# A change to a kernel

A Trainium2 kernel in raw Bass. Each change is traced through the code before it is run; then its result is given, and at the end why.

## The inputs

From the reference program:

~~~python
D_MODEL = 1024
BATCH = 1
SEQ = 1024
DEPTH = 1
CTX_LEN = 256
GRID_W = 64
N_MIXERS = 4
GROUP_WIDTH = D_MODEL // N_MIXERS
HEAD_DIM = 64
N_HEADS = GROUP_WIDTH // HEAD_DIM
CHUNK = 64
CONV_K = 3
GLA_GATE_RANK = 16
GLA_GATE_NORM = 16.0
RWKV_DECAY_RANK = 32
RWKV_A_RANK = 32
RWKV_G_RANK = 64
RWKV_GN_EPS = 64e-5
SSM_STATE = 128
SSM_GROUPS = 2
SSM_HPG = N_HEADS // SSM_GROUPS
SSM_XBC = GROUP_WIDTH + 2 * SSM_GROUPS * SSM_STATE
N_EXPERTS = 64
TOP_K = 8
EXPERT_DIM = 256
SHARED_DIM = 256
ROUTED_SCALE = 2.5
MOE_BLOCK = 128
RMS_EPS = 1e-6
IN_SPLITS = (
    GROUP_WIDTH, GROUP_WIDTH, GROUP_WIDTH, GROUP_WIDTH, GLA_GATE_RANK, GLA_GATE_RANK,
    GROUP_WIDTH, GROUP_WIDTH, GROUP_WIDTH, RWKV_DECAY_RANK, RWKV_DECAY_RANK, RWKV_A_RANK, RWKV_G_RANK,
    GROUP_WIDTH, SSM_XBC, N_HEADS, N_HEADS,
    3 * GROUP_WIDTH, GROUP_WIDTH, N_HEADS, N_HEADS, N_HEADS, N_HEADS,
)
IN_WIDTH = sum(IN_SPLITS)
kernel_name = "hymba_style_bidir_hybrid_moe_block"
~~~

The reference program's inputs, by name, type and shape:

~~~text
x: float32 [1, 1024, 1024]
c: float32 [1, 1024]
ctx: float32 [1, 256, 1024]
c_ctx: float32 [1024]
norm1_g: float32 [1, 1024]
norm2_g: float32 [1, 1024]
w_mod: float32 [1, 1024, 6144]
b_mod: float32 [1, 6144]
w_in: float32 [1, 1024, 4056]
w_out: float32 [1, 1024, 1024]
gla_gate_w2: float32 [1, 2, 16, 256]
gla_gate_b: float32 [1, 2, 256]
gla_norm_g: float32 [1, 256]
rwkv_w_w2: float32 [1, 2, 32, 256]
rwkv_w0: float32 [1, 2, 256]
rwkv_a_w2: float32 [1, 32, 256]
rwkv_a0: float32 [1, 256]
rwkv_g_w2: float32 [1, 64, 256]
rwkv_k_k: float32 [1, 256]
rwkv_k_a: float32 [1, 256]
rwkv_r_k: float32 [1, 4, 64]
rwkv_ln_g: float32 [1, 256]
rwkv_ln_b: float32 [1, 256]
ssm_conv_w: float32 [1, 3, 3, 768]
ssm_conv_b: float32 [1, 768]
ssm_A_log: float32 [1, 2, 4]
ssm_dt_bias: float32 [1, 2, 4]
ssm_D: float32 [1, 4]
ssm_norm_g: float32 [1, 256]
dn_conv_w: float32 [1, 3, 3, 768]
dn_A_log: float32 [1, 2, 4]
dn_dt_bias: float32 [1, 2, 4]
dn_norm_g: float32 [1, 256]
router_w: float32 [1, 1024, 64]
router_bias: float32 [1, 64]
exp_w_gate: float32 [1, 64, 1024, 256]
exp_w_up: float32 [1, 64, 1024, 256]
exp_w_down: float32 [1, 64, 256, 1024]
sh_w_gate: float32 [1, 1024, 256]
sh_w_up: float32 [1, 1024, 256]
sh_w_down: float32 [1, 256, 1024]
final_norm_g: float32 [1024]
~~~

## The kernel

This version passes the check below. Parts that the changes do not touch are left out, as marked.

~~~python
import concourse.bass as bass
from concourse import mybir
from contextlib import ExitStack
F32 = mybir.dt.float32
I32 = mybir.dt.int32
U32 = mybir.dt.uint32
ALU = mybir.AluOpType
ACT = mybir.ActivationFunctionType
AX = mybir.AxisListType
P = 128
D = 1024
KC = D // P
SEQ, CTX = 1024, 256
# ... lines 14 to 17 left out
NH, HD = 4, 64
# ... lines 19 to 22 left out
NE, TOPK, ED = 64, 8, 256
# ... lines 24 to 35 left out
class Carve:
    def __init__(self, arena, at):
        self.arena, self.at = arena, at
    def take(self, *shape):
# ... lines 40 to 47 left out
        elif len(shape) == 3:
            view = view.rearrange("p (a b c) -> p a b c", a=shape[0], b=shape[1])
        elif len(shape) == 4:
# ... lines 51 to 97 left out
def constants(nc, k, pool, made, ident_made):
# ... lines 99 to 101 left out
    for buf, value in todo:
        nc.gpsimd.memset(buf, value).then_inc(made, 1)
        n += 1
    pool.wait_ge(made, n)
    nc.gpsimd.affine_select(out=k.ident, in_=k.ident, compare_op=ALU.not_equal, fill=1.0, base=0,
                            pattern=[[-1, P]], channel_multiplier=1).then_inc(ident_made, 1)
    for buf, op, base, cm, step, fill in (
            (k.ge, ALU.is_ge, 0, -1, 1, 0.0), (k.gt, ALU.is_gt, 0, -1, 1, 0.0),
            (k.le, ALU.is_ge, 0, 1, -1, 0.0), (k.lt, ALU.is_gt, 0, 1, -1, 0.0)):
        nc.gpsimd.affine_select(out=buf, in_=buf, compare_op=op, fill=fill, base=base,
                                pattern=[[step, P]], channel_multiplier=cm).then_inc(made, 1)
        n += 1
    for b in (16, 32, 64):
        v = k.blk[b].rearrange("p (n b) -> p n b", b=b)
        nc.gpsimd.affine_select(out=v, in_=v, compare_op=ALU.is_ge, fill=0.0, base=0,
                                pattern=[[-b, P // b], [0, b]], channel_multiplier=1).then_inc(made, 1)
        n += 1
        pool.wait_ge(made, n)
        nc.gpsimd.affine_select(out=v, in_=v, compare_op=ALU.is_ge, fill=0.0, base=b - 1,
                                pattern=[[b, P // b], [0, b]], channel_multiplier=-1).then_inc(made, 1)
        n += 1
    pool.wait_ge(made, n)
    TT = nc.gpsimd.tensor_tensor
    TT(k.lvl[32], k.blk[32], k.blk[16], ALU.subtract).then_inc(made, 1)
    TT(k.lvl[64], k.blk[64], k.blk[32], ALU.subtract).then_inc(made, 1)
    TT(k.lvl[128], k.ones, k.blk[64], ALU.subtract).then_inc(made, 1)
    for d in range(2):
        incl = k.incl[d]
        TT(k.glamask[d], incl, k.blk[64], ALU.mult).then_inc(made, 1)
        TT(k.dmask[d], k.strict[d], k.blk[16], ALU.mult).then_inc(made, 1)
        TT(k.dmaskT[d], k.strictT[d], k.blk[16], ALU.mult).then_inc(made, 1)
        nc.gpsimd.tensor_scalar(k.cap[d], incl, -1.0, BIG, ALU.add, ALU.mult).then_inc(made, 1)
        nc.gpsimd.tensor_scalar(k.floor[d], k.strict[d], -1.0, -BIG, ALU.add, ALU.mult).then_inc(made, 1)
        n += 5
    n += 3
    pool.wait_ge(made, n)
    for d in range(2):
        nc.gpsimd.tensor_scalar(k.glacum[d], k.glamask[d], 1.0 / 16.0, None, ALU.mult).then_inc(made, 1)
        n += 1
    pool.wait_ge(made, n)
def front(nc, k, ctx, cr, x, ctx_in, c, c_ctx, w_mod, b_mod, norm1_g):
    sem = lambda n: ctx.semaphore(n)
    made, ident_made, zeroed = sem("constants_made"), sem("identity_made"), sem("vectors_zeroed")
# ... lines 145 to 147 left out
    sq, xn_ready, turned, out = (sem("squares_summed"), sem("xn_ready"), sem("x_turned"),
# ... lines 149 to 151 left out
    W = cr.take(2, KC, D)
    X = cr.take(NT, D)
    R = cr.take(512)
# ... lines 155 to 165 left out
    with nc.Block() as block:
        @block.gpsimd
        def _(pool):
            nc.gpsimd.memset(sc, 0.0).then_inc(zeroed, 1)
            constants(nc, k, pool, made, ident_made)
# ... lines 171 to 183 left out
        def _(act):
# ... lines 185 to 193 left out
            for g, (j, a, b) in enumerate(groups):
                for c_ in range(KC // 2):
                    act.wait_ge(turned, g * KC + c_ + 1)
# ... lines 197 to 200 left out
        def _(pe):
# ... lines 202 to 214 left out
            for g, (j, a, b) in enumerate(groups):
# ... lines 216 to 218 left out
                for c_ in range(KC):
# ... lines 220 to 224 left out
                    last.then_inc(turned, 1)
        @block.vector
        def _(dve):
# ... lines 228 to 251 left out
            for g, (j, a, b) in enumerate(groups):
                for c_ in range(KC // 2, KC):
                    dve.wait_ge(turned, g * KC + c_ + 1)
# ... lines 255 to 260 left out
class LateModulation:
# ... lines 262 to 295 left out
    def leave(self, act):
        act.wait_ge(self.used, KC)
        self.nc.scalar.copy(self.R, self.k.ps[0][:, :]).then_inc(self.rows_out, 1)
def gla(nc, k, ctx, cr, w_in, gate_w2, gate_b, norm_g, y_dram, c, w_mod, b_mod, norm2_g):
# ... lines 300 to 310 left out
    S, SM, tmp, tmp2 = cr.take(2, 2, 2 * HD), cr.take(2, 2, HD), cr.take(2, 2, HD), cr.take(2, 2, HD)
    glT, W2 = cr.take(TOK), cr.take(2 * GW)
    CH, DS = cr.take(4 * NT), cr.take(2 * GW)
    WG, low_end = cr.take(KC, 32), cr.at
    W = W0, cr.take(KC, 2 * GW)
# ... lines 316 to 318 left out
    SQ, GS, Y = (post.take(XT, GW) for _ in range(3))
# ... lines 320 to 329 left out
    turned, vec_in = sem("mod_columns"), sem("mod_vectors_loaded")
# ... lines 331 to 345 left out
    score, update, masked, state, result, result_out, vch = (sem("scores"), sem("updates"), sem("masked"), sem("state"),
                                                             sem("result"), sem("result_out"), sem("dve_chain"))
# ... lines 348 to 356 left out
    def product(p):
        g, t = p // NT, p % NT
        width = 2 * GW if t >= CT else GW
        at = GW if (g == 0 and t < CT) else 0
        return g, t, slice(at, at + width), slice(g * 2 * GW + at, g * 2 * GW + at + width), width
    with nc.Block() as block:
# ... lines 363 to 385 left out
        def _(pe):
# ... lines 387 to 421 left out
            for p in range(NPROD):
                g, t, ws, _to, width = product(p)
# ... lines 424 to 435 left out
                elif p < NT + NT // 2:
                    for n in range(2):
                        chunk_sums(2 * (p - NT) + n)
                elif p == NT + NT // 2:
# ... lines 440 to 449 left out
            def turn(i, d):
                pe.wait_ge(scaled, 2 * i + d + 1)
                for n in range(4):
                    last = nc.tensor.transpose(pt[d][:, n * P:(n + 1) * P], QK[:, i % 2, d, n * P:(n + 1) * P],
                                               k.ident)
                last.then_inc(qk_turned, 1)
# ... lines 456 to 493 left out
            for i in range(NT):
# ... lines 495 to 501 left out
                for d in range(2):
                    if live(i + 1):
                        turn(i + 1, d)
# ... lines 505 to 507 left out
        def _(act):
# ... lines 509 to 515 left out
            for p in range(NPROD):
                _g, t, _ws, to, width = product(p)
                if p % 2 == 0:
                    act.wait_ge(done, p + 1)
                    nc.scalar.copy(QKVG[:, t, to], k.ps[p % 4][:, 0:width]).then_inc(out[0], 1)
# ... lines 521 to 537 left out
            for i in range(NT):
                if i + 2 < NT:
                    exponents(i + 2)
                if live(i + 1):
                    for d in range(2):
                        act.wait_ge(qk_turned, 2 * (i + 1 - CT) + d + 1)
                        turned = pt[d].rearrange("p (n m) -> p n m", n=4)
                        to = QT[:, (i + 1) % 2, d].rearrange("p (h m) -> p h m", h=NH)
                        nc.scalar.copy(KT[:, (i + 1) % 2, d].rearrange("p (n m) -> p n m", n=2), turned[:, 2:4])
                        nc.scalar.copy(to[0:HD, 0::2], turned[0:HD, 0:2])
                        nc.scalar.copy(to[HD:P, 1::2], turned[HD:P, 0:2]).then_inc(turned_out, 1)
        @block.vector
        def _(dve):
# ... lines 551 to 572 left out
            for p in range(NPROD):
                _g, t, _ws, to, width = product(p)
# ... lines 575 to 629 left out
    with nc.Block() as block:
# ... lines 631 to 643 left out
        def _(pe):
# ... lines 645 to 648 left out
            last.then_inc(turned, 1)
# ... lines 650 to 655 left out
        def _(dve):
# ... lines 657 to 668 left out
            dve.wait_ge(turned, 1)
# ... lines 670 to 677 left out
def mamba(nc, k, ctx, cr, w_in, conv_w, conv_b, a_log, dt_bias, d_skip, norm_g, y_dram, c, w_mod, b_mod):
    sem = lambda n: ctx.semaphore("ssm_" + n)
    C = cr.take(6, TOK)
    T = cr.take(NT, 4 * P)
# ... lines 682 to 684 left out
    U = cr.take(6, TOK)
    DTT, ID4, WDT = cr.take(TOK), cr.take(2 * NH), cr.take(KC, 32)
    W = [cr.take(KC, 384), cr.take(KC, 384)]
# ... lines 688 to 709 left out
    with nc.Block() as block:
# ... lines 711 to 725 left out
        def _(pe):
# ... lines 727 to 733 left out
            def turn(t):
                if t == 0:
                    pe.wait_ge(csilu, 4)
                    pe.wait_ge(taps_out, 1)
                    pe.wait_ge(v_ready, 1)
                if t >= 4:
                    pe.wait_ge(t_out, t - 3)
                for m in range(4):
                    last = nc.tensor.transpose(k.ps[4 + t % 4][:, m * P:(m + 1) * P], C[:, m, t * P:(t + 1) * P], k.ident)
                last.then_inc(tr, 1)
            for p, (m, (a, w)) in enumerate(mains):
# ... lines 745 to 774 left out
                for t in (2 * (p - TURN_AT), 2 * (p - TURN_AT) + 1):
                    if 0 <= t < NT:
                        turn(t)
        @block.scalar
        def _(act):
            def leave(lo, hi):
                for p in range(lo, hi):
                    m, (a, w) = mains[p]
                    act.wait_ge(done, p + 1)
                    if m < 6:
                        nc.scalar.copy(U[:, m, a:a + w], k.ps[p % 4][:, 0:w]).then_inc(out, 1)
                    else:
                        nc.scalar.copy(Z[:, a // P - CT, :], k.ps[p % 4][:, 0:GW]).then_inc(out, 1)
                    for t in (2 * (p - 1 - TURN_AT), 2 * (p - 1 - TURN_AT) + 1):
                        if 0 <= t < NT:
                            act.wait_ge(tr, t + 1)
                            nc.scalar.copy(T[:, t], k.ps[4 + t % 4][:, :]).then_inc(t_out, 1)
# ... lines 792 to 797 left out
            for n, (a, w) in enumerate(blocks):
                act.wait_ge(dt_done, n + 1)
                nc.scalar.copy(DTT[:, a:a + w], k.ps[4 + n][:, 0:w]).then_inc(dtt_out, 1)
# ... lines 801 to 850 left out
    S, tmp, tmp2 = cr.take(2, GW), cr.take(2, GW), cr.take(2, GW)
# ... lines 852 to 854 left out
    SEL = cr.take(2, P)
# ... lines 856 to 865 left out
    with nc.Block() as block:
# ... lines 867 to 881 left out
        def _(pe):
# ... lines 883 to 901 left out
            def products(i, d):
# ... lines 903 to 918 left out
                if i + 1 < NT:
                    for g in range(2):
                        c = slice(GW + g * P, GW + (g + 1) * P)
                        last = nc.tensor.matmul(k.ps[4 + d][:, c], T[:, t, c], XE[:, i % 2, d, g * P:(g + 1) * P],
# ... lines 923 to 932 left out
        def _(act):
            def decays(i):
                if i >= 2:
                    act.wait_ge(closed, step(i - 2, 1))
                for d in range(2):
                    t = tile(i, d)
                    for h in range(NH):
                        c = slice(h * HD, (h + 1) * HD)
                        last = nc.scalar.activation(XD[:, i % 2, d, c], T[:, t, c], ACT.Identity,
# ... lines 942 to 996 left out
                    capped(i + 1, 0)
                close(i, 0)
                if i + 1 < NT:
                    capped(i + 1, 1)
                    if live(i + 1):
                        mix(i + 1, 0)
                close(i, 1)
                if live(i + 1):
                    mix(i + 1, 1)
    cr = Carve(cr.arena, top)
    par_in, silu, ready, written, vch2 = (sem("post_loaded"), sem("post_silu"), sem("post_ready"), sem("post_written"),
                                          sem("post_chain"))
    gain, dsk = cr.take(GW), cr.take(NH)
    Y, SQ, GS = (cr.take(XT, GW) for _ in range(3))
    ss, rs, rt = (cr.take(XT * 2) for _ in range(3))
    with nc.Block() as block:
        @block.sync
        def _(sp):
            sp.dma_start(gain, norm_g[0:1, :].to_broadcast([P, GW])).then_inc(par_in, 16)
            sp.dma_start(dsk, d_skip[0:1, :].to_broadcast([P, NH])).then_inc(par_in, 16)
            late.load(sp, 5, KC)
            sp.wait_ge(ready, 1)
            write_out(sp, Y, y_dram, 1, written)
        @block.scalar
        def _(act):
            late.silu(act)
            nc.scalar.activation(GS, Z, ACT.Silu).then_inc(silu, 1)
            late.leave(act)
        @block.tensor
        def _(pe):
            late.products(pe, lambda w, h: w[:, h * 512:(h + 1) * 512])
            pe.wait_ge(picks, 4)
            pe.wait_ge(late.rows_out, 1)
            for n in range(2):
                r = slice(64 * n, 64 * n + 64)
                for h in range(2):
                    last = nc.tensor.matmul(k.ps[1 + 2 * n + h][:, :], SEL[r, h], late.R[r, :], start=True, stop=True)
            last.then_inc(spread, 1)
        @block.vector
        def _(dve):
            chain = Chain(dve, vch2)
            dve.wait_ge(par_in, 32)
            for h in range(NH):
                c = slice(h * HD, (h + 1) * HD)
                last = nc.vector.scalar_tensor_tensor(Y[:, :, c], T[:, CT:, c], dsk[:, h:h + 1], O[:, 0, :, c],
                                                      ALU.mult, ALU.add)
            chain(last)
            chain(nc.vector.tensor_tensor(Y, Y, O[:, 1], ALU.add))
            dve.wait_ge(silu, 1)
            chain(nc.vector.tensor_tensor(Y, Y, GS, ALU.mult))
            chain(nc.vector.tensor_tensor(SQ, Y, Y, ALU.mult))
            groups = lambda b: b.rearrange("p t (g n) -> p (t g) n", g=2)
            chain(nc.vector.tensor_reduce(ss, groups(SQ), AX.X, ALU.add))
            chain(nc.vector.tensor_scalar(ss, ss, 1.0 / P, RMS_EPS, ALU.mult, ALU.add))
            rsqrt(nc, chain, ss, rs, rt)
            chain(nc.vector.tensor_tensor(groups(Y), groups(Y), over(rs, P), ALU.mult))
            nc.vector.tensor_tensor(Y, Y, each(gain, XT), ALU.mult).then_inc(ready, 1)
            dve.wait_ge(gates_b, 32)
            dve.wait_ge(spread, 1)
            for n in range(2):
                for h in range(2):
                    g = k.gate[n][:, h * 512:(h + 1) * 512]
                    nc.vector.tensor_tensor(g, g, k.ps[1 + 2 * n + h][:, :], ALU.add)
def half(n):
    return slice(HD * n, HD * n + HD)
def chunk(step, d):
    return step if d == 0 else (2 * CT - 1 - step if step < 2 * CT else 2 * NT + 2 * CT - 1 - step)
class Halves:
    def __init__(self, nc, k, cr):
        self.strict, self.causal = cr.take(2, HD), cr.take(2, HD)
        self.b16, self.l32, self.l64, self.ident = (cr.take(HD) for _ in range(4))
    def build(self, nc, k, chain):
        for a in range(2):
            r = half(a)
            for d in range(2):
                nc.vector.tensor_scalar(self.strict[r, d], k.strict[d][r, r], -1.0, BIG, ALU.add, ALU.mult)
                nc.vector.tensor_copy(self.causal[r, d], k.cap[d][r, r])
            nc.vector.tensor_copy(self.b16[r], k.blk[16][r, r])
            nc.vector.tensor_copy(self.l32[r], k.lvl[32][r, r])
            nc.vector.tensor_copy(self.l64[r], k.lvl[64][r, r])
            last = nc.vector.tensor_copy(self.ident[r], k.ident[r, r])
            chain(last)
class Solve:
    NPE, NACT, NDVE = 10, 5, 11
    PE_AT = {"square": 1, "y2": 2, "fourth": 3, "y4": 4, "eighth": 5, "y8": 6, "t32": 7, "y32": 8, "t64": 9, "y64": 10}
    ACT_AT = {"square": 1, "fourth": 2, "eighth": 3, "t32": 4, "t64": 5}
    DVE_AT = {"turned": 1, "y1": 2, "square_turned": 3, "y2": 4, "fourth_turned": 5, "y4": 6, "y8": 7, "y8_turned": 8,
              "y32": 9, "y32_turned": 10, "y64": 11}
    def __init__(self, nc, sem, cr, consts, banks):
        self.nc, self.c, self.banks = nc, consts, banks
        self.N0, self.N32, self.N64, self.Y = (cr.take(2, 8, HD) for _ in range(4))
        self.M, self.N, self.X, self.T = (cr.take(8, HD) for _ in range(4))
        self.pe_s, self.act_s, self.dve_s = sem("inv_products"), sem("inv_act_copies"), sem("inv_dve_results")
    def pe_done(self, eng, p, what):
        eng.wait_ge(self.pe_s, p * self.NPE + self.PE_AT[what])
    def act_done(self, eng, p, what):
        eng.wait_ge(self.act_s, p * self.NACT + self.ACT_AT[what])
    def dve_done(self, eng, p, what):
        eng.wait_ge(self.dve_s, p * self.NDVE + self.DVE_AT[what])
    def product(self, bank, lhsT, rhs):
        for x in range(8):
            for a in range(2):
                r = half(a)
                last = self.nc.tensor.matmul(self.banks[bank][r, x * HD:(x + 1) * HD], lhsT[r, x], rhs[r, x],
                                             start=True, stop=True)
        last.then_inc(self.pe_s, 1)
    def tensor(self, pe, k, p):
        N0, N32, N64, Y = (b[:, p % 2] for b in (self.N0, self.N32, self.N64, self.Y))
        if k == 1:
            self.dve_done(pe, p, "turned")
            self.product(0, self.M, N0)
        elif k == 2:
            self.act_done(pe, p, "square")
            self.dve_done(pe, p, "y1")
            self.product(2, self.N, Y)
            self.dve_done(pe, p, "square_turned")
            self.product(0, self.M, self.N)
        elif k == 3:
            self.act_done(pe, p, "fourth")
            self.dve_done(pe, p, "y2")
            self.product(2, self.N, Y)
            self.dve_done(pe, p, "fourth_turned")
            self.product(0, self.M, self.N)
        elif k == 4:
            self.act_done(pe, p, "eighth")
            self.dve_done(pe, p, "y4")
            self.product(2, self.N, Y)
        elif k == 5:
            self.dve_done(pe, p, "y8")
            self.product(1, N32, Y)
        elif k == 6:
            self.act_done(pe, p, "t32")
            self.dve_done(pe, p, "y8_turned")
            self.product(2, self.X, self.T)
        elif k == 7:
            self.dve_done(pe, p, "y32")
            self.product(1, N64, Y)
        elif k == 8:
            self.act_done(pe, p, "t64")
            self.dve_done(pe, p, "y32_turned")
            self.product(2, self.X, self.T)
    def scalar(self, act, k, p):
        made = {1: "square", 2: "fourth", 3: "eighth", 5: "t32", 7: "t64"}
        if k not in made:
            return
        self.pe_done(act, p, made[k])
        b = [bank[:, :].rearrange("p (x j) -> p x j", x=8) for bank in self.banks]
        dst, src = (self.N, b[0]) if k <= 3 else (self.T, b[1])
        self.nc.scalar.copy(dst, src).then_inc(self.act_s, 1)
    def vector(self, dve, k, p):
# ... lines 1147 to 1152 stand in the diff
            self.nc.vector.tensor_tensor(Y, Y, self.banks[2].rearrange("p (x j) -> p x j", x=8),
                                         ALU.add).then_inc(self.dve_s, 1)
        if k == 0:
            turn(self.M, self.N0[:, p % 2])
# ... lines 1157 to 1169 stand in the diff
            add("y8", "y4")
        elif k == 5:
            self.dve_done(dve, p, "y8")
            turn(self.X, Y)
        elif k == 6:
            add("y32", "y8")
            self.dve_done(dve, p, "y32")
            turn(self.X, Y)
        elif k == 8:
            add("y64", "y32")
def convolved(nc, chain, U, C, WC, cts, n_ct, lo):
    grid = lambda buf, ct: buf[:, ct, CTX:].rearrange("p (r c) -> p r c", c=GRID)
    for ct in cts:
        last = nc.vector.tensor_scalar(C[:, ct, lo:], U[:, ct, lo:], WC[:, 4 * n_ct + ct:4 * n_ct + ct + 1], None, ALU.mult)
    chain(last)
    for tap in (0, 1, 2, 3, 5, 6, 7, 8):
        dr, dc = tap // 3 - 1, tap % 3 - 1
        r0, r1 = max(0, -dr), ROWS - max(0, dr)
        c0, c1 = max(0, -dc), GRID - max(0, dc)
        for ct in cts:
            w = WC[:, tap * n_ct + ct:tap * n_ct + ct + 1]
            o = grid(C, ct)[:, r0:r1, c0:c1]
            last = nc.vector.scalar_tensor_tensor(o, grid(U, ct)[:, r0 + dr:r1 + dr, c0 + dc:c1 + dc], w, o,
                                                  ALU.mult, ALU.add)
            if dr == 0 and lo == 0:
                a, b = max(0, -dc), CTX - max(0, dc)
                o = C[:, ct, a:b]
                last = nc.vector.scalar_tensor_tensor(o, U[:, ct, a + dc:b + dc], w, o, ALU.mult, ALU.add)
        if tap < 8:
            chain(last)
    return last
NCH = 2 * NT
def deltanet(nc, k, ctx, cr, w_in, conv_w, a_log, dt_bias, norm_g, yT_dram):
    sem = lambda n: ctx.semaphore("dn_" + n)
    hv = heads
    H = Halves(nc, k, cr)
    C, ZT = cr.take(6, TOK), cr.take(2, TOK)
    TKV = cr.take(NCH, 4, HD)
    BETA, G, TOT, LK, LQ = cr.take(NCH, 2, 2), cr.take(NCH, 2, 2), cr.take(NCH, 2, 2), cr.take(NCH, 2), cr.take(NCH, 2)
    A1, B, Q, CA, CQ, CK, GL = (cr.take(NCH, 2, 2) for _ in range(7))
    keep = cr.at
    U = cr.take(6, TOK)
    SQ = U
    BAT, ID4, WBA = cr.take(TOK), cr.take(16), cr.take(KC, 32)
    W = [cr.take(KC, 384), cr.take(KC, 384)]
    TAPS = 54
    WR, WC = cr.take(P), cr.take(TAPS)
    RAW, V, SG, SU, SW, SL = (cr.take(NCH, 4, 2) for _ in range(6))
    GC, SS = cr.take(NCH, 2, 2), cr.take(2, NCH, 2)
    par, bias, al = cr.take(2, 2 * NH), cr.take(2, 2), cr.take(2, 2)
    view = w_in[0].rearrange("(p c) n -> p c n", c=KC)
    ba_in, qk_in, kv_in, z_in, taps_in, par_in = (sem("ba_w_loaded"), [sem(f"qk_w_{c}_loaded") for c in range(KC // 2)],
                                                  sem("kv_w_loaded"), sem("z_w_loaded"), sem("taps_loaded"),
                                                  sem("rates_loaded"))
    pad, id4, ba_done, bat_out, qk_used, done, out = (sem("ba_w_padded"), sem("stacked_identity"), sem("ba_done"),
                                                      sem("ba_out"), sem("qk_w_used"), sem("product_done"),
                                                      sem("product_out"))
    taps_turned, taps_out, acc, silu, ach, vch = (sem("taps_turned"), sem("taps_out"), sem("conv_sum_done"),
                                                  sem("conv_silu_done"), sem("rates_act_chain"), sem("rates_chain"))
    sq, small, grams = sem("squares"), sem("gates_turned"), sem("norms_summed")
    raw, u_rdy, e_rdy, w_rdy, l_rdy, gc_rdy, cum, cum_out, cols, tr = (
        sem("gates_raw"), sem("abs_ready"), sem("exp_ready"), sem("one_plus_ready"), sem("ln_ready"),
        sem("decays_ready"), sem("cumulated"), sem("cumulated_out"), sem("columns_ready"), sem("chunks_turned"))
    t_out = [sem("chunks_out_by_act"), sem("chunks_out_by_dve")]
    eal, lnk = sem("exp_a"), sem("norm_logs")
    blocks = [(0, 512), (512, 512), (1024, 256)]
    late = [(CTX, 512), (CTX + 512, 512)]
    mains = [(m, span) for m in range(8) for span in (blocks if 2 <= m < 6 else late)]
    ends = [max(p for p, (m, _s) in enumerate(mains) if m <= 2 * pair + 1) + 1 for pair in range(3)]
    RAW_AT, TAPS_AT, CUM_AT, Q_AT, K_AT, TURN_AT = 0, 1, 3, 10, 14, 17
    with nc.Block() as block:
        @block.sync
        def _(sp):
            sp.wait_ge(pad, 1)
            sp.dma_start(WBA[:, :, 0:16], view[:, :, D_BA:D_BA + 16]).then_inc(ba_in, 16)
            for c in range(KC // 2):
                cs = slice(2 * c, 2 * c + 2)
                sp.dma_start(W[0][:, cs], view[:, cs, D_QKV:D_QKV + 384]).then_inc(qk_in[c], 16)
            sp.dma_start(WR[0:TAPS, :], conv_w.rearrange("a kh kw (ct p) -> (a kh kw ct) p", p=P)).then_inc(taps_in, 16)
            sp.dma_start(par[:, 0], dt_bias.rearrange("a d h -> a (d h)").to_broadcast([P, 2 * NH])).then_inc(par_in, 16)
# ... lines 1250 to 1254 left out
        def _(pe):
# ... lines 1256 to 1262 left out
            def norms(pair):
                pe.wait_ge(sq, pair + 1)
                for m in (2 * pair, 2 * pair + 1):
                    for n in range(NCH):
                        src = SQ[:, m, n * HD:(n + 1) * HD] if pair == 1 or n * HD >= CTX else SQ[:, m, CTX:CTX + HD]
                        for a in range(2):
                            at = (pair * NCH + n) * 2 + m % 2
                            last = nc.tensor.matmul(k.ps[7][half(a), at:at + 1], src[half(a)], k.ones[half(a), 0:1],
# ... lines 1271 to 1345 left out
        def _(act):
            chain = Chain(act, ach)
            def leave(lo, hi):
                for p in range(lo, hi):
                    m, (a, w) = mains[p]
                    act.wait_ge(done, p + 1)
                    dst = U[:, m, a:a + w] if m < 6 else ZT[:, m - 6, a:a + w]
                    nc.scalar.copy(dst, k.ps[p % 4][:, 0:w]).then_inc(out, 1)
# ... lines 1354 to 1363 left out
            for n, (a, w) in enumerate(blocks):
                act.wait_ge(ba_done, n + 1)
                nc.scalar.copy(BAT[:, a:a + w], k.ps[4 + n][:, 0:w]).then_inc(bat_out, 1)
# ... lines 1367 to 1387 left out
            for n in (0, 2, 4):
                act.wait_ge(tr, n + 1)
                nc.scalar.copy(*turned_to(n)).then_inc(t_out[0], 1)
            leave(len(mains) - 1, len(mains))
            gated(2)
            for n in (6, 8):
                act.wait_ge(tr, n + 1)
                nc.scalar.copy(*turned_to(n)).then_inc(t_out[0], 1)
# ... lines 1396 to 1469 left out
    S, t1, t2, RHS, UU, TQ = (cr.take(4, HD) for _ in range(6))
# ... lines 1471 to 1483 left out
    with nc.Block() as block:
        @block.tensor
        def _(pe):
# ... lines 1487 to 1540 left out
            def solve(p, u):
                s = 2 * p + u
                if u == 0:
                    inv.dve_done(pe, p, "y64")
# ... lines 1545 to 1580 left out
        def _(pool):
            TT = nc.gpsimd.tensor_tensor
            def terms(dst, cols, masks, p, done):
                for d in range(2):
                    for u in range(2):
                        c = chunk(2 * p + u, d)
                        x = d * 4 + u * 2
                        last = TT(dst[:, x:x + 2], over(cols[:, c, d], HD), each(masks[:, d], 2), ALU.add)
                last.then_inc(done, 1)
            def gram_k(p):
# ... lines 1591 to 1593 left out
                if p >= 2:
                    inv.pe_done(pool, p - 2, "t64")
                pool.wait_ge(n_rdy, p + 1)
                TT(inv.N0[:, p % 2], NF, each(H.b16, 8), ALU.mult)
# ... lines 1598 to 1617 left out
        def _(act):
# ... lines 1619 to 1626 left out
            def solve(p, u):
                s = 2 * p + u
                act.wait_ge(us, s + 1)
                nc.scalar.copy(UU.rearrange("p x j -> p (x j)"), b_u[:, 0:GW]).then_inc(uu, 1)
# ... lines 1631 to 1633 left out
        def _(dve):
# ... lines 1635 to 1655 left out
            def scaled(dst, src, cols, s):
                for d in range(2):
                    last = TT(dst[:, 2 * d:2 * d + 2], src[:, 2 * d:2 * d + 2], over(cols[:, chunk(s, d), d], HD),
# ... lines 1659 to 1719 left out
def turned_out(nc, k, ctx, cr, name, O, GZ, norm_g, yT_dram):
    sem = lambda n: ctx.semaphore(name + "_post_" + n)
    gain_in, ready, tr, yr, written, vch = (sem("gain_loaded"), sem("normed"), sem("turned"), sem("y_ready"),
                                            sem("written"), sem("chain"))
    gain = cr.take(2)
    SQ, ON = cr.take(2 * XT, 2, HD), cr.take(2 * XT, 2, HD)
# ... lines 1726 to 1767 left out
def rwkv(nc, k, ctx, cr, low, w_in, w_w2, w0, a_w2, a0, g_w2, k_k, k_a, r_k, ln_g, ln_b, yT_dram, w_out, WO):
# ... lines 1769 to 1772 left out
    SIG = cr.take(4, TOK)
    CUM = cr.take(4, TOK)
    W = [Carve(cr.arena, cr.at - 4 * TOK).take(KC, 384)]
# ... lines 1776 to 1781 left out
    KZ, KB, TV = cr.take(2, TOK), cr.take(2, TOK), cr.take(NCH, 2, HD)
# ... lines 1783 to 1788 left out
    SQ = cr.take(2, TOK)
    R, K, V = RKV[:, 0:2], RKV[:, 2:4], RKV[:, 4:6]
# ... lines 1791 to 1806 left out
    bank = lambda p: k.ps[(p + 3) % 4]
    K_DONE, V_DONE, GATED = 6, 12, 9
    SQUARES, NORMS, ROOTS, TURNS = 7, 9, 10, 12
    with nc.Block() as block:
        @block.sync
        def _(sp):
# ... lines 1813 to 1822 left out
            for g in range(6):
                src = w0[0:1, g // 2] if g < 4 else a0
                sp.dma_start(bias[:, g:g + 1], src[0:1, (g % 2) * P:(g % 2 + 1) * P].rearrange("a p -> p a")).then_inc(
# ... lines 1826 to 1906 left out
        def _(act):
# ... lines 1908 to 1914 left out
            for p, (m, to, (a, w)) in enumerate(mains):
                act.wait_ge(done, p + 1)
                nc.scalar.copy(RKV[:, to, a:a + w], bank(p)[:, 0:w]).then_inc(out, 1)
                for n in (2 * p, 2 * p + 1):
                    if n < len(jobs):
                        (g, b), (ja, jw) = jobs[n], blocks[jobs[n][1]]
                        act.wait_ge(mm, n + 1)
                        dst = SIG[:, g, ja:ja + jw] if g < 4 else KB[:, g - 4, ja:ja + jw]
                        nc.scalar.activation(dst, k.ps[4 + n % 4][:, 0:jw], ACT.Sigmoid,
# ... lines 1924 to 1940 left out
                for n in (2 * (p - TURNS - 1), 2 * (p - TURNS - 1) + 1):
                    if 0 <= n < 4:
                        act.wait_ge(tr, n + 1)
                        nc.scalar.copy(TV[:, 4 * n:4 * n + 4], k.ps[6 + n % 2][:, :].rearrange(
                            "p (c q j) -> p c q j", c=4, q=2)).then_inc(tv_out, 1)
            act.wait_ge(tr, 5)
            nc.scalar.copy(TV[:, 16:20], k.ps[6][:, :].rearrange("p (c q j) -> p c q j", c=4, q=2)).then_inc(tv_out, 1)
# ... lines 1948 to 2004 left out
    S, t1 = (lo.take(4, HD) for _ in range(2))
# ... lines 2006 to 2013 left out
    t_ps, tb, rs, rhs, us, uu, outs, moved, o_done, och = (
        sem("turned"), sem("turned_out"), sem("right_sides"), sem("right_sides_out"), sem("u_ready"), sem("u_copied"),
# ... lines 2016 to 2025 left out
    with nc.Block() as block:
        @block.tensor
        def _(pe):
# ... lines 2029 to 2047 left out
            def gram_t(p):
# ... lines 2049 to 2051 left out
                for src, bank in ((BS, b_a), (KS, b_b)):
                    for x in range(8):
                        for a in range(2):
                            r = half(a)
                            last = nc.tensor.matmul(bank[r, x * HD:(x + 1) * HD], src[r, x], H.ident[r], start=True,
# ... lines 2057 to 2090 left out
            def solve(p, u):
                s = 2 * p + u
                if u == 0:
                    inv.dve_done(pe, p, "y64")
# ... lines 2095 to 2127 left out
        def _(pool):
            def gram_k(p):
                if p >= 2:
                    inv.pe_done(pool, p - 2, "t64")
                pool.wait_ge(n_rdy, p + 1)
                TT = nc.gpsimd.tensor_tensor
                TT(inv.N0[:, p % 2], NF, each(H.b16, 8), ALU.mult)
# ... lines 2135 to 2138 left out
        def _(act):
            def prepare(p):
                if p >= 1:
                    act.wait_ge(ready, p)
                for d in range(2):
                    t = toks(p, d)
                    src = lambda b: b[:, 2 * d:2 * d + 2, t]
                    nc.scalar.activation(wide(E[:, 0], d), src(EXC), ACT.Exp, scale=DECAY)
                    nc.scalar.activation(wide(E[:, 1], d), src(INC), ACT.Exp, scale=-DECAY)
                    last = nc.scalar.activation(wide(E[:, 2], d), src(INC), ACT.Exp, scale=DECAY)
                last.then_inc(expd, 1)
            def gram_t(p):
                act.wait_ge(t_ps, p + 1)
                nc.scalar.copy(TB[:, p % 2], x8(b_a[:, :]))
                nc.scalar.copy(TK[:, p % 2], x8(b_b[:, :])).then_inc(tb, 1)
            def right(p, u):
                s = 2 * p + u
                act.wait_ge(rs, s + 1)
                nc.scalar.copy(RHS.rearrange("p x j -> p (x j)"), b_u[:, 0:GW]).then_inc(rhs, 1)
            def solve(p, u):
                s = 2 * p + u
                act.wait_ge(us, s + 1)
                nc.scalar.copy(UU.rearrange("p x j -> p (x j)"), b_u[:, GW:]).then_inc(uu, 1)
            weave_wide(PAIRS, lambda stage, p: inv.scalar(act, stage, p), prepare, None, None, gram_t, right, solve, None)
        @block.vector
        def _(dve):
# ... lines 2165 to 2179 left out
            def masked(dst, bank, mask):
                dxj = lambda b: b.rearrange("p (d x) j -> p d x j", d=2)
                return TT(dxj(dst), dxj(x8(bank[:, :])), mask.unsqueeze(2).to_broadcast([P, 2, 4, HD]), ALU.mult)
# ... lines 2183 to 2220 left out
    SQ, ON = cr.take(2 * XT, 2, HD), cr.take(2 * XT, 2, HD)
    mu, ms, rs_, rt = (cr.take(2 * XT * 2) for _ in range(4))
    RK, YT = cr.take(2, SEQ), cr.take(2, SEQ)
# ... lines 2224 to 2233 left out
    with nc.Block() as block:
# ... lines 2235 to 2246 left out
        def _(act):
            for n in range(4):
                q, c = quarter(n)
                act.wait_ge(gate, n + 1)
                nc.scalar.copy(GT[:, q, c], k.ps[n % 2][:, :]).then_inc(g_out, 1)
# ... lines 2252 to 2310 left out
def weave_wide(pairs, inv, prepare, gram_k, gram_q, gram_t, right, solve, result):
# ... lines 2312 to 2314 left out
    for p in range(-1, pairs + 1):
        for what, arg in order:
# ... lines 2317 to 2321 left out
            elif what is inv:
                if 0 <= p < pairs:
                    what(arg, p)
            elif p >= 1:
                what(p - 1, arg)
def mixed_out(nc, k, ctx, cr, x, W, y_dram, yT_dram, xn_dram, X1, HT):
# ... lines 2328 to 2343 left out
    with nc.Block() as block:
# ... lines 2345 to 2367 left out
        def _(pe):
            def turn(t):
                pe.wait_ge(y_in[t % 2], 16 * (t // 2 + 1))
                if t >= 1:
                    pe.wait_ge(ya, t)
                    pe.wait_ge(yd, t)
                for c in range(KY):
                    last = nc.tensor.transpose(ps[c // 2][:, (c % 2) * P:(c % 2 + 1) * P],
                                               Y[:, t % 2, c * P:(c + 1) * P], k.ident)
                last.then_inc(yt, 1)
            turn(0)
            for t in range(XT + 1):
                if t + 1 < XT:
                    turn(t + 1)
# ... lines 2382 to 2406 left out
        def _(act):
            def turned(t):
# ... lines 2409 to 2411 left out
                nc.scalar.copy(YT[:, t % 2, 0:256], ps[0][:, 0:256]).then_inc(ya, 1)
            turned(0)
            for t in range(XT + 1):
                if t + 1 < XT:
                    turned(t + 1)
# ... lines 2417 to 2429 left out
        def _(dve):
            chain = Chain(dve, vch)
            def turned(t):
# ... lines 2433 to 2436 left out
            turned(0)
            for t in range(XT + 1):
                if t + 1 < XT:
                    turned(t + 1)
# ... lines 2441 to 2462 left out
def shared_and_route(nc, k, ctx, cr, HT, router_w, router_b, wg, wu, wd, X1, base_dram, DST, WK, TAB, LAST,
# ... lines 2464 to 2476 left out
    T = cr.take(2, 512)
# ... lines 2478 to 2481 left out
    M, W, RK, DS, R, SEL, RNK, TOT = (cr.take(XT, NE) for _ in range(8))
# ... lines 2483 to 2493 left out
    flat = lambda b: b.rearrange("p t e -> p (t e)")
    kc = lambda w: w.rearrange("(p c) n -> p c n", c=KC)
    ps = k.ps
    with nc.Block() as block:
# ... lines 2498 to 2518 left out
        def _(pe):
# ... lines 2520 to 2540 left out
            nc.tensor.matmul(ps[5][:, :], k.gt, flat(M), start=True, stop=True)
            nc.tensor.matmul(ps[6][:, :], k.ones, flat(M), start=True, stop=True).then_inc(cum, 1)
# ... lines 2543 to 2571 left out
        def _(act):
# ... lines 2573 to 2578 left out
            nc.scalar.copy(LT[:, 0], ps[5][:, :]).then_inc(turned_in, 1)
            act.wait_ge(half_lg, 2)
            nc.scalar.copy(LT[:, 1], ps[6][:, :]).then_inc(turned_in, 1)
# ... lines 2582 to 2592 left out
        def _(dve):
# ... lines 2594 to 2621 left out
            TT(M, RK, SB, ALU.not_equal).then_inc(m_ready, 1)
            dve.wait_ge(m_ready, 1)
            for t in range(XT):
                last = nc.vector.tensor_tensor_scan(R[:, t], ONE, M[:, t], 0.0, ALU.mult, ALU.add)
            chain(last)
            chain(TT(R, R, M, ALU.mult))
            dve.wait_ge(cum, 1)
            nc.vector.tensor_copy(flat(RNK), ps[5][:, :])
            chain(nc.vector.tensor_copy(flat(TOT), ps[6][:, :]))
# ... lines 2631 to 2657 left out
            chain(TT(W, SC, M, ALU.mult))
# ... lines 2659 to 2695 left out
            for n in range(2 * XT):
# ... lines 2697 to 2700 left out
                TT(T[:, n % 2], ps[1 + n % 4][:, :], k.gate[1][:, c], ALU.mult).then_inc(out, 1)
                dve.wait_ge(out, n + 1)
                TT(X1[:, n // 2, c], X1[:, n // 2, c], T[:, n % 2], ALU.add).then_inc(base, 1)
# ... lines 2704 to 2706 left out
        self.half = t + off // 2 if off // 2 else t
# ... lines 2708 to 2711 left out
def experts(nc, k, ctx, cr, wg, wu, wd, xn_dram, y_dram, TAB, END, IDX):
# ... lines 2713 to 2718 left out
    turned, xa, xd, half_up, up, sil = (sem("rows_turned"), sem("xT_by_act"), sem("xT_by_dve"), sem("half_up_done"),
# ... lines 2720 to 2753 left out
    with nc.Block() as block:
# ... lines 2755 to 2842 left out
        def _(pe):
            def turn(b, n=1):
                hold(pe, g_in[b.q], b.half * 16 + 16)
                if n:
                    hold(pe, xa, b.n)
                    hold(pe, xd, b.n)
                for c in range(KC):
                    last = nc.tensor.transpose(ps[c // 4][:, (c % 4) * P:(c % 4 + 1) * P], G[:, b.q, c::KC], k.ident)
                last.then_inc(turned, 1)
            def hidden(b):
# ... lines 2853 to 2858 left out
                W = WGU[:, slot, :, :, :].rearrange("p a g c n -> p (a g) c n")
# ... lines 2860 to 2879 left out
            def widen(b):
# ... lines 2881 to 2886 left out
                W = WD[:, slot, :, :].rearrange("p a f n -> p (a f) n")
# ... lines 2888 to 2900 left out
            def step(b0, b1, b3):
# ... lines 2902 to 2904 left out
                if b3 is not None:
                    turn(b3)
            turn(Turn.at(0), 0)
            turn(Turn.at(1))
            hidden(Turn.at(0))
            fold(Turn.at(0))
            turn(Turn.at(2))
# ... lines 2912 to 2918 left out
        def _(act):
            def flat_half(b):
                hold(act, turned, b.n + 1)
# ... lines 2922 to 2928 left out
            def store(b):
                hold(act, dn, b.n + 2)
                hold(act, st[b.q], b.half * 16 + 16)
                nc.scalar.copy(YB[:, b.q, 0:512], ps[6][:, :]).then_inc(ya, 1)
# ... lines 2933 to 2935 left out
            def fold(b):
                hold(act, ht, b.n + 1)
                nc.scalar.copy(HT[:, b.q], ps[4][:, 0:2 * P].rearrange("p (f n) -> p f n", f=2)).then_inc(hto, 1)
            def low(b, n=1):
# ... lines 2940 to 2943 left out
                nc.scalar.copy(copy_of(2, LOW), part_of(slot, LOW)).then_inc(lo_a, 1)
                return slot
            def high(b, slot, n=1):
                if n:
                    hold(act, up, b.n + 1)
                nc.scalar.copy(copy_of(2, HIGH), part_of(slot, HIGH)).then_inc(hi_a, 1)
# ... lines 2950 to 2976 left out
        def _(dve):
            def flat_half(b):
                hold(dve, turned, b.n + 1)
# ... lines 2980 to 3218 left out
~~~

## The check

Each version is built for the chip and then run in the instruction-level simulator with its race detector on. The run must end, and the outputs must be finite and agree with the reference within bounds. A version can fail by a data race, a semaphore race, a deadlock, NaN or inf, wrong values, a read of memory that it has not written, or a refusal by the build. The simulator fills memory that was never written with NaN and refuses most reads of bytes that still belong to an earlier tile.

## Change 1, to the kernel above

~~~diff
--- before.py
+++ after.py
@@ -1147,6 +1147,8 @@
         Y = self.Y[:, p % 2]
         flat = lambda b: b.rearrange("p x j -> p (x j)")
         turn = lambda dst, src: self.nc.vector.transpose(flat(dst), flat(src)).then_inc(self.dve_s, 1)
+        def lifted(dst):
+            self.nc.vector.transpose(flat(dst), self.banks[0][:, :]).then_inc(self.dve_s, 1)
         def add(made, before):
             self.pe_done(dve, p, made)
             self.dve_done(dve, p, before)
@@ -1157,13 +1159,13 @@
             self.dve_done(dve, p, "turned")
             self.nc.vector.tensor_tensor(Y, self.M, each(self.c.ident, 8), ALU.add).then_inc(self.dve_s, 1)
         elif k == 1:
-            self.act_done(dve, p, "square")
+            self.pe_done(dve, p, "square")
             self.dve_done(dve, p, "y1")
-            turn(self.M, self.N)
+            lifted(self.M)
         elif k == 2:
             add("y2", "y1")
-            self.act_done(dve, p, "fourth")
-            turn(self.M, self.N)
+            self.pe_done(dve, p, "fourth")
+            lifted(self.M)
         elif k == 3:
             add("y4", "y2")
         elif k == 4:
~~~

### Trace

1. The diff, in order.
 - Hunk 1 adds `lifted(dst)`, a VectorE transpose from `self.banks[0][:, :]` (PSUM) into `dst`, incrementing `dve_s` by 1.
 - Hunk 2, `k == 1`: the wait changes from `act_done "square"` to `pe_done "square"`, and the source from `self.N` to bank 0.
 - Hunk 2, `k == 2`: the same change for "fourth". The destination stays `self.M`.

2. Counts. `lifted` increments `dve_s` once, as `turn` did, so `square_turned` stays 3 and `fourth_turned` stays 5. For p=0 the waits on `pe_s` are 1 and 3; for p=1 they are 11 and 13. `product` increments once per call, in the order square, y2, fourth, and so on. `NDVE = 11` holds for the last pair too. No cycle appears: PE's square needs only `turned`, and its "fourth" needs `act_done "square"` and `square_turned`, neither of which now waits on the other.

3. Are operand and values the same? `scalar` views the bank as `"p (x j) -> p x j", x=8` and copies it whole into `N`, which is `take(8, HD)`, 512 fp32. The flattened `N` and `banks[0][:, :]` are therefore both [128, 512] of the same numbers. VectorE may read PSUM, there is a single PSUM input, and the output is in SBUF. The transpose works in 32×32 blocks in both versions. `product` writes both halves `r` and all eight `x`, so all 128×512 elements are written before `pe_s` rises.

4. Does the new read meet a later PE write of bank 0? PE at `k == 2` does `self.dve_done(pe, p, "square_turned")` before `self.product(0, self.M, self.N)`. At `k == 3` it waits for "fourth_turned" before writing "eighth". Each write by the solver thus follows the DVE read. Which other work might share `banks[0]` cannot be told, since the constructor call is left out.

5. Does the write of `M` race with PE reading `M`? The square product reads `M`, and `pe_done "square"` precedes the overwrite; `pe_done "fourth"` does the same at `k == 2`. `y1` also reads `M` on DVE, and `dve_done "y1"` stands before `lifted`. The dropped ACT wait had guarded DVE's read of `N`, which no longer happens. ACT's rewrite of `N` with "fourth" still follows y2's read: ACT waits for the later fourth product, and matmuls complete in program order.

6. Who else reads bank 0 in the same window? At `k == 1` ACT runs `self.pe_done(act, p, made[k])`, then `self.nc.scalar.copy(dst, src)` with `src = b[0]`, the whole of bank 0. DVE now waits on the same `pe_s` value, 1 for p=0, and reads the whole of bank 0. After that shared increment neither engine waits on the other: ACT never tests `dve_s` in `scalar`, and DVE no longer tests `act_s`. DVE's further wait, `y1` (2), is on its own earlier result, computable while PE is still squaring, so it gives no order to ACT.

7. Are two reads harmless? As memory contents, yes. The Trainium skill on PSUM says otherwise for the bank: two engines on one bank and quadrant at the same time raise `PSUM_COLLISION`, with ScalarE-read against VectorE-read included, and colliding reads mostly return wrong data. Here all four quadrants of one bank are read by both. The old code kept the pair apart, because DVE read the SBUF copy `N`.

8. The same pair recurs at `k == 2`: ACT's "fourth" copy and DVE's `lifted` both wait on `pe_s` 3 (13 for p=1). `add("y2", "y1")` comes before it on DVE and may delay DVE, but y2 is issued before the fourth product, so that delay is no order against ACT. "eighth" is read by ACT alone. The pattern holds for every pair through the last, and in both users of `Solve`.

9. Weighing. Counts, values, `M`, and the PE rewrites are closed by printed waits. What stays open is bank 0 read by ScalarE and VectorE after one common increment, first at the square of p=0. It is an unordered PSUM bank conflict. The doubt is whether the detector counts two reads; the bank rule does. The forecast is a data race of the bank-conflict kind, ahead of any wrong value.

Verdict before the run: it fails with a data race (chance of passing: 38 in 100).

### Result

The version failed with a data race.

~~~text
PsumBankConflict: PSUM bank conflict (core 0): DVE READ(bank0) and the earlier Activation READ(bank0) both use PSUM bank 0, partitions 0-31, and nothing orders them: the earlier instruction is Activation instruction #430 and engine DVE is only synchronized with Activation instructions through #429.
Prior Instruction I-7994 : ACT TensorCopy wait:S[dn_inv_products]>=1 out=[dt.float32@arena_set+40880:[[52800, 128], [1, 512]]] in=[dt.float32@bank0_set:[[512, 128], [1, 512]]]  update:S[dn_inv_act_copies]++1
Current Instruction I-8186 : DVE StreamTranspose wait:S[dn_inv_dve_results]>=2 out=[dt.float32@arena_set+40368:[[52800, 128], [1, 512]]] in=[dt.float32@bank0_set:[[512, 128], [1, 512]]]  update:S[dn_inv_dve_results]++1
~~~

## Trying a fix

Steps 6 to 8 found this fault. Activation #430, `I-7994`, is the "square" copy of bank 0 (`dn_inv_products` >= 1). `I-8186` is DVE's `lifted`, whose printed wait is `y1` (`dn_inv_dve_results` >= 2). A repair that keeps both reads of bank 0 must order them: ACT waits for the transpose at stages 1 and 2, so DVE still needs no ACT copy.

~~~diff
--- before.py
+++ after.py
@@ -1141,4 +1141,6 @@
             return
         self.pe_done(act, p, made[k])
+        if k <= 2:
+            self.dve_done(act, p, {1: "square_turned", 2: "fourth_turned"}[k])
         b = [bank[:, :].rearrange("p (x j) -> p x j", x=8) for bank in self.banks]
         dst, src = (self.N, b[0]) if k <= 3 else (self.T, b[1])
~~~

ACT now reads bank 0 only after `dve_s` reaches 3 or 5 (plus 11 per pair), and PE's rewrite still waits for both readers. No count changes. Inside the solver there is no cycle: `square_turned` needs PE's square and `y1`, and `fourth_turned` needs no ACT copy later than "square". The risk is in left-out weave work, where DVE may wait for later ACT work, or may have relied on the dropped ACT wait. A pass is likely. Chance of passing: 85 in 100.

The patched version passed the check.

The pass confirms that the two reads of bank 0 are now ordered at both stages and that the added ACT waits do not deadlock; the patched version was not run on a chip. The patch cures the fault and keeps the transposes straight out of PSUM, ahead of ACT's copies. It gives up the overlap of the two reads: ACT's "square" and "fourth" copies now wait for VectorE. Neither stage's wait was tested alone.

## Why change 1 failed

The deciding rule, on the Trainium skill's PSUM page and in the message's "nothing orders them", counts reads against reads. Before the change, `self.act_done(dve, p, "square")` with `turn(self.M, self.N)` protected these lines, since VectorE read only the SBUF copy; "fourth" was the same. By that page a chip would be harmed if the reads overlap: a collision raises an error and colliding reads mostly return wrong data.

The trace in hindsight. Steps 6 and 7 decided it: the missing order between the two engines, and the bank rule. The result settles step 9's doubt: the detector does count two reads. The pair at `k == 2` in step 8 follows from the code, but the failing run stopped at the square, so no message shows it. That step's "both users of `Solve`" rests partly on constructor calls left out; the message shows only the `dn_` one. Step 4 left open who else shares bank 0; the patched version, which still has both VectorE reads of that bank, passed without a conflict there.

To carry over. When a VectorE read is moved from an SBUF copy back to the PSUM bank it came from, check whether ScalarE's copy out of that bank is still ordered against it, in either direction: a common wait on the matmul is not enough, since two reads of one bank and quadrant conflict too.
